# A change to a kernel

A Trainium2 kernel in Tile for eight cores. Each change is traced through the code before it is run; then its result is given, and at the end why.

## The inputs

From the reference program:

~~~python
D_MODEL = 2048
BATCH = 1
SEQ = 512
DEPTH = 1
NSA_HEADS = 8
NSA_KV_GROUPS = 2
NSA_HG = NSA_HEADS // NSA_KV_GROUPS
NSA_DK = 128
NSA_WIDTH = NSA_HEADS * NSA_DK
KV_W = NSA_KV_GROUPS * NSA_DK
CMP_BLOCK = 32
CMP_STRIDE = 16
SEL_BLOCK = 64
SEL_TOPN = 16
WINDOW = 512
Q_BLOCK = 128
FORCE = 1e4
NEG = -1e30
RET_HEADS = 4
RET_DK = 256
RET_DV = 256
RET_WIDTH = RET_HEADS * RET_DV
RET_CHUNK = 128
ROPE_BASE = 10000.0
GN_EPS = 1e-6
MIX_WIDTH = NSA_WIDTH + RET_WIDTH
T5_BUCKETS = 32
T5_MAX_DIST = 128
D_FF = 4 * D_MODEL
NORM_EPS = 1e-6
IN_SIZES = [NSA_WIDTH, 6 * KV_W, 3 * NSA_HEADS, RET_HEADS * RET_DK, RET_HEADS * RET_DK, RET_WIDTH, RET_WIDTH]
D_IN = sum(IN_SIZES)
IN_OFFSETS = np.cumsum(IN_SIZES)[:-1].tolist()
kernel_name = "hymba_nsa_retention_sandwich_block"
_drawn_inputs = setup_float32
def setup_float32(seed: int = 0) -> dict:
    key = jax.random.key(0)
    ks = jax.random.split(key, 20)
    f32 = jnp.float32
    def nrm(k, shape, scale):
        return jax.random.normal(k, shape, f32) * scale
    def gain(k):
        return 1.0 + nrm(k, (DEPTH, D_MODEL), 0.05)
    LDK = CMP_BLOCK * NSA_DK
    return {
        "x": nrm(ks[0], (BATCH, SEQ, D_MODEL), 1.0),
        "norm_mix_pre": gain(ks[1]),
        "w_in": nrm(ks[2], (DEPTH, D_MODEL, D_IN), D_MODEL ** -0.5),
        "cmp_pe_k": nrm(ks[3], (DEPTH, CMP_BLOCK, NSA_DK), 0.1),
        "cmp_w1_k": nrm(ks[4], (DEPTH, LDK, NSA_DK), LDK ** -0.5),
        "cmp_b1_k": nrm(ks[5], (DEPTH, NSA_DK), 0.02),
        "cmp_w2_k": nrm(ks[6], (DEPTH, NSA_DK, NSA_DK), NSA_DK ** -0.5),
        "cmp_pe_v": nrm(ks[7], (DEPTH, CMP_BLOCK, NSA_DK), 0.1),
        "cmp_w1_v": nrm(ks[8], (DEPTH, LDK, NSA_DK), LDK ** -0.5),
        "cmp_b1_v": nrm(ks[9], (DEPTH, NSA_DK), 0.02),
        "cmp_w2_v": nrm(ks[10], (DEPTH, NSA_DK, NSA_DK), NSA_DK ** -0.5),
        "t5_bias": nrm(ks[11], (T5_BUCKETS, NSA_HEADS), 0.2),
        "w_out": nrm(ks[12], (DEPTH, MIX_WIDTH, D_MODEL), MIX_WIDTH ** -0.5),
        "norm_mix_post": gain(ks[13]),
        "norm_mlp_pre": gain(ks[14]),
        "w_up": nrm(ks[15], (DEPTH, D_MODEL, D_FF), D_MODEL ** -0.5),
        "w_down": nrm(ks[16], (DEPTH, D_FF, D_MODEL), D_FF ** -0.5),
        "norm_mlp_post": gain(ks[17]),
    }
def setup_float32(seed=0):
    import zlib
    import numpy as np
    out = dict(_drawn_inputs(seed))
    spreads = {}
    factors = {'cmp_pe_k': 8.0, 'cmp_b1_k': 56.422, 'cmp_b1_v': 7.102}
    for name, (base, spread) in spreads.items():
        noise = np.random.default_rng([zlib.crc32(name.encode()), seed]).standard_normal(out[name].shape)
        drawn = base * np.exp(spread * noise) if base else spread * noise
        out[name] = __import__('jax').numpy.asarray(drawn.astype(out[name].dtype))
    for name, factor in factors.items():
        out[name] = (out[name] * factor).astype(out[name].dtype)
    return out
def setup_inputs():
    return {k: jnp.asarray(v).astype(jnp.bfloat16) for k, v in setup_float32(0).items()}
~~~

## The kernel

This version passes the check below.

~~~python
import math
from contextlib import ExitStack
import numpy as np
import ml_dtypes
import concourse.bass as bass
import concourse.tile as tile
from concourse import mybir
from concourse.replica_groups import get_cc_xor_peer_info
from concourse.kernels.custom_comms.operand import DstId, remote_transfer
BF = mybir.dt.bfloat16
F32 = mybir.dt.float32
AF = mybir.ActivationFunctionType
OP = mybir.AluOpType
AX = mybir.AxisListType
W8 = ("core_a", "core_b", "hbm")
GROUPS = [list(range(8))]
D = 2048
KT = 16
def input_shard_spec():
    return {
        "t5_bias": (None, W8),
        "w_up": (None, None, W8),
        "w_down": (None, W8, None),
    }
def _bf(a):
    return np.ascontiguousarray(np.asarray(a, np.float32).astype(ml_dtypes.bfloat16))
def _consts():
    c = {}
    c["ident"] = _bf(np.eye(128))
    c["anti"] = _bf(np.eye(128)[::-1])
    rel = 511 - np.arange(1024)
    n = np.maximum(rel, 0)
    nf = np.maximum(n, 1).astype(np.float32)
    large = 16 + (np.log(nf / np.float32(16)) / np.float32(np.log(8.0)) * np.float32(16)).astype(np.int32)
    bucket = np.where(n < 16, n, np.minimum(large, 31))
    bucket = np.where(rel < 0, 32, bucket)
    c["onehot"] = _bf(np.arange(33)[:, None] == bucket[None, :])
    f = np.arange(128)
    inv = 10000.0 ** (-2.0 * f / 256.0)
    ang = np.arange(512)[None, :] * inv[:, None]
    c["rope"] = _bf(np.concatenate([np.cos(ang), np.sin(ang)], axis=1))
    lg = np.log(1.0 - np.exp2(-5.0 - np.arange(4)))
    diff = np.arange(512)[None, :] - np.arange(128)[:, None]
    c["decay"] = _bf(np.where(diff[None] >= 0, np.exp(np.maximum(diff, 0)[None] * lg[:, None, None]), 0.0) / 16.0)
    sel = np.zeros((128, 2, 32), np.float32)
    for j in range(2):
        for p in range(128):
            sel[p, j, j * 16 + p % 16] = 1.0
    c["sel"] = _bf(sel.reshape(128, 64))
    c["gsum"] = np.ascontiguousarray((np.arange(128)[:, None] % 16 == np.arange(128)[None, :] % 16).astype(np.float32) / D)
    c["rowok"] = np.ascontiguousarray((np.arange(128) >= 31).astype(np.float32)[:, None])
    return c
def kernel(tc, ins, outs):
    ET = mybir.EngineType
    with tc.manual_schedule(engines={ET.PE, ET.Activation, ET.DVE, ET.Pool, ET.SP}):
        _kernel(tc, ins, outs)
def _kernel(tc, ins, outs):
    nc = tc.nc
    out = outs[0]
    C = _consts()
    T = {k: nc.inline_tensor(v, name="kc_" + k) for k, v in C.items()}
    x = ins["x"]
    w_in = ins["w_in"]
    V = nc.vector
    A = nc.scalar
    G = nc.gpsimd
    MMf = nc.tensor.matmul
    TP = nc.tensor.transpose
    COL = {}
    def open_col(names_dsts):
        cx = tc.collective(replica_groups=GROUPS, shared_outs=[d for _, d in names_dsts], sems=len(names_dsts), stream="main")
        cc = cx.__enter__()
        for i, (n, d) in enumerate(names_dsts):
            COL[n] = (cc, cc.sems[i], d)
        return cx
    def send(name, src, pattern, sizes=None, a2a=False):
        cc, sem, dst = COL[name]
        kw = {"rearrange": pattern} if a2a else {"repeat": pattern, "sizes": sizes}
        inc = cc.remote_dma_broadcast_einops(dst, src, remote_sem=sem, **kw)
        cc.wait_inc(sem, inc, acquire=[dst])
    def send_pair(name, src):
        cc, sem, dst = COL[name]
        for arm in tc.SwitchCoreId([mybir.EngineType.Pool], n=128):
            to = get_cc_xor_peer_info(arm.logical, 1)
            cc.remote_dma(dst, src, remote_sem=sem, pid=to.peer_pid, routing_id=to.peer_routing_id, dma_engine_mask=to.peer_dma_mask)
        cc.wait_inc(sem, 16, acquire=[dst])
    def send_quad(name, src, slots):
        cc, sem, dst = COL[name]
        for arm in tc.SwitchCoreId([mybir.EngineType.Pool], n=128):
            tos = [get_cc_xor_peer_info(arm.logical, i) for i in range(4)]
            cc.remote_dma_fused([remote_transfer(dst_ids=[DstId(rid=to.peer_routing_id, pnc=to.peer_pid) for to in tos], dma_engine_mask=0xFFFF,
                                                 remote_sem=sem.sem, src=src, dsts=[slots[arm.logical % 4]] * 4)])
        cc.wait_inc(sem, 64, acquire=[dst])
    def after(dma, inst):
        tc.add_manual_dep(dma.ins, inst.ins.name, mybir.DependencyInfo(mybir.DependencyClass.Sync, mybir.DependencyReason.DATA), reason="pace the weight loads")
    st = ExitStack()
    with st:
        def pool(name, side=None):
            return tc.sbuf_pool(name=name, bufs=1, side=side, reuse_waits="tile")
        P = st.enter_context(pool("pers"))
        PS = st.enter_context(tc.tile_pool(name="psum", bufs=1, space=bass.MemoryType.PSUM))
        DR = st.enter_context(tc.tile_pool(name="dram", bufs=1, space=bass.MemoryType.DRAM))
        def mm():
            return PS.tile([128, 512], F32, name="mm", tag="mm", bufs=5)
        def trp(shape):
            return PS.tile(shape, BF, name="tr", tag="tr", bufs=2)
        def acc():
            return PS.tile([128, 512], F32, name="acc", tag="acc", bufs=1)
        def cp(eng, o, i):
            if eng is A:
                return A.copy(o, i)
            return eng.tensor_copy(o, i)
        warm = P.tile([128, 512], BF, name="warm")
        V.memset(warm[:], 0.0)
        eps = P.tile([128, 1], F32, name="eps")
        V.memset(eps[:], 1e-6)
        eps2 = P.tile([128, 1], F32, name="eps2")
        A.activation(eps2[:], eps[:], AF.Copy)
        ident = P.tile([128, 128], BF, name="ident")
        anti = P.tile([128, 128], BF, name="anti")
        sel = P.tile([128, 64], BF, name="sel")
        gsum = P.tile([128, 128], F32, name="gsum")
        mhalf = P.tile([128, 4], F32, name="mhalf")
        V.memset(mhalf[:], -0.5)
        wup = [P.tile([128, KT, 256], BF, name=f"wup{f}") for f in range(3)]
        wout = P.tile([128, 2, D], BF, name="wout")
        gains = {n: P.tile([128, 256], BF, name=n) for n in ("norm_mix_post", "norm_mlp_pre", "norm_mlp_post")}
        gpost, gmlp, gfin = gains["norm_mix_post"], gains["norm_mlp_pre"], gains["norm_mlp_post"]
        xs = P.tile([128, 4, 256], BF, name="xs")
        x1 = P.tile([128, 4, 256], F32, name="x1")
        ysc = [P.tile([128, 4, 512], BF, name=f"ysc{i}", tag="y", bufs=4) for i in range(4)]
        rs = [P.tile([128, D], BF, name=f"rs{t}") for t in range(4)]
        xst = ExitStack()
        X = xst.enter_context(pool("xch"))
        rb = X.tile([128, 512], F32, name="rb")
        rst = ExitStack()
        R = rst.enter_context(pool("proj", side="right"))
        xtst = ExitStack()
        XT = xtst.enter_context(pool("xtp"))
        gpre16 = R.tile([16, 128], BF, name="gpre16")
        S = nc.sync
        S.dma_start(out=gpre16[:], in_=ins["norm_mix_pre"][0, :].rearrange("(k p) -> k p", p=128))
        S.dma_start(out=ident[:], in_=T["ident"][:, :])
        xt = XT.tile([128, 4, D], BF, name="xt")
        xo = XT.tile([128, 1024], BF, name="xo")
        for t in range(4):
            S.dma_start(out=xt[:, t, 0:1024], in_=x[0, t * 128:(t + 1) * 128, 0:1024])
        pid = nc.partition_id()
        hd = pid // 2
        par = pid % 2
        qd = pid % 4
        gsl = pid // 4
        W = {n: R.tile([128, KT, 67 if n == "cmp" else (256 if n == "kq" else 128)], BF, name="w_" + n) for n in ("kv", "kq", "vr", "cmp", "qa", "gr")}
        def wsl(off, n):
            return w_in[0, :, bass.ds(off, n)].rearrange("(k p) c -> p k c", p=128)
        rope = ysc[0][:, 0:2, :].rearrange("p a b -> p (a b)")
        onehot = ysc[0][0:33, 2:4, :].rearrange("p a b -> p (a b)")
        w1 = R.tile([64, 32, 128], BF, name="w1")
        peT = R.tile([64, 32], BF, name="peT")
        tbl = R.tile([33, 1], BF, name="tbl")
        V.memset(tbl[32:33, :], -1e30)
        decay = X.tile([128, 512], BF, name="decay")
        rowok = X.tile([128, 1], F32, name="rowok")
        w2 = X.tile([128, 2, 128], BF, name="w2")
        b1 = X.tile([128, 2], BF, name="b1")
        def load_kq(h):
            S.dma_start(out=W["kq"][:, h * 8:h * 8 + 8, :], in_=w_in[0, h * 1024:(h + 1) * 1024, bass.ds(3608 - 1024 * par + hd * 256, 256)].rearrange("(k p) c -> p k c", p=128))
        load_kq(0)
        for t in range(4):
            S.dma_start(out=xt[:, t, 1024:2048], in_=x[0, t * 128:(t + 1) * 128, 1024:2048])
        for h in range(2):
            S.dma_start(out=xo[h * 64:(h + 1) * 64, :], in_=x[0, bass.ds(pid * 64, 64), h * 1024:(h + 1) * 1024])
        load_kq(1)
        S.dma_start(out=tbl[0:32, :], in_=ins["t5_bias"][:, :], allow_slow_non_contiguous=True)
        S.dma_start(out=onehot, in_=T["onehot"][:, :])
        S.dma_start(out=W["vr"][:], in_=wsl(pid * 128 + 4632, 128))
        S.dma_start(out=rope, in_=T["rope"][:, :])
        pe = R.tile([32, 64], BF, name="pe")
        for i, nm in enumerate("kv"):
            S.dma_start(out=pe[:, i * 32:(i + 1) * 32], in_=ins["cmp_pe_" + nm][0][:, bass.ds(qd * 32, 32)])
        load_kv = S.dma_start(out=W["kv"][:], in_=wsl(qd * 256 + gsl * 128 + 1536, 128))
        S.dma_start(out=anti[:], in_=T["anti"][:, :])
        S.dma_start(out=decay[:], in_=T["decay"][bass.ds(hd, 1), :, :].rearrange("o p c -> (o p) c"))
        S.dma_start(out=rowok[:], in_=T["rowok"][:, :])
        for i, nm in enumerate("kv"):
            S.dma_start(out=w2[:, i, :], in_=ins["cmp_w2_" + nm][0])
            S.dma_start(out=b1[:, i:i + 1], in_=ins["cmp_b1_" + nm][0, :].rearrange("(p o) -> p o", o=1), allow_slow_non_contiguous=True)
        identf = R.tile([128, 128], F32, name="identf")
        onesf = R.tile([128, 128], F32, name="onesf")
        gpref = R.tile([128, KT], F32, name="gpref")
        hT = R.tile([128, KT, 512], BF, name="hT")
        rbs = R.tile([128, 64], F32, name="rbs")
        rb3 = rb[:].rearrange("p (r c) -> p r c", r=8)
        xsrc1 = X.tile([128, 512], BF, name="xsrc1")
        xdst1 = X.tile([128, 4, 512], BF, name="xdst1")
        xsrh = X.tile([128, 62], BF, name="xsrh")
        xdsth = X.tile([128, 8, 62], BF, name="xdsth")
        xsrc2 = X.tile([128, 2, 512], BF, name="xsrc2")
        xdst2 = X.tile([128, 8, 1024], BF, name="xdst2")
        vsrc = X.tile([128, 4, 128], BF, name="vsrc")
        mv = X.tile([128, 4, 2], F32, name="mv")
        pst = X.tile([128, 4, 2], F32, name="pst")
        xpeer = xdst2[:, 0, :]
        col = open_col([("rb", rb3), ("kq", xpeer), ("kv", xdst1[:]), ("st", pst[:]), ("h", xdsth[:])])
        for i in range(8):
            wp = mm()
            MMf(wp[:], lhsT=warm[:, 0:128], rhs=warm[:], start=True, stop=True)
        V.memset(onesf[:], 1.0)
        V.tensor_copy(identf[:], ident[:])
        gp0 = trp([128, 16])
        TP(gp0[:], gpre16[:], ident[0:16, 0:16])
        V.tensor_copy(gpref[:], gp0[:])
        ss = R.tile([128, 1], F32, name="ss")
        hsel = R.tile([128, 64], F32, name="hsel")
        V.tensor_tensor(hsel[:], identf[:, 0:64], identf[:, 64:128], OP.add)
        junk = XT.tile([128, 1024], BF, name="junk")
        ms = R.tile([64, 1], F32, name="ms")
        dgo = R.tile([64, 64], F32, name="dgo")
        rstd = R.tile([128, 4], F32, name="rstd")
        def own1():
            g = mm()
            MMf(g[0:64, 0:1], lhsT=hsel[:], rhs=ss[:], start=True, stop=True)
            V.tensor_scalar(ms[:], g[0:64, 0:1], 1.0 / D, 1e-6, OP.mult, OP.add)
            G.tensor_tensor(ms[:], ms[:], mhalf[0:64, 0:1], OP.pow)
        def own2():
            V.tensor_scalar(dgo[:], identf[0:64, 0:64], ms[:], None, OP.mult)
            g = mm()
            MMf(g[:, 0:64], lhsT=onesf[0:64, :], rhs=dgo[:], start=True, stop=True)
            after(load_kv, V.tensor_copy(rbs[:], g[:, 0:64]))
            send("rb", rbs[:], "R p c -> S p R c")
        def xtr(t, h, eng, b0=0, b1=8, bank="tr"):
            pt = PS.tile([128, 8, 128], BF, name="xtr", tag=bank, bufs=2 if bank == "tr" else 5)
            for k in range(b0, b1):
                TP(pt[:, k, :], xt[:, t, (h * 8 + k) * 128:(h * 8 + k + 1) * 128], ident[:])
            z = slice(h * 8 + b0, h * 8 + b1)
            if eng is not A:
                eng.tensor_tensor(hT[:, z, t * 128:(t + 1) * 128], pt[:, b0:b1, :], gpref[:, z].unsqueeze(2).to_broadcast([128, b1 - b0, 128]), OP.mult)
            else:
                for k in range(b0, b1):
                    A.activation(hT[:, h * 8 + k, t * 128:(t + 1) * 128], pt[:, k, :], AF.Copy, scale=gpref[:, h * 8 + k:h * 8 + k + 1])
        def kqp(ps, k0, k1, c0=0):
            for k in range(k0, k1):
                MMf(ps[:], lhsT=W["kq"][:, k, c0:c0 + 128], rhs=hT[:, k, :], start=(k == 0), stop=(k == KT - 1))
        xtr(0, 0, V)
        xtr(1, 0, A, bank="mm")
        xtr(2, 0, V)
        xtr(3, 0, A, 5, 8, bank="mm")
        xtr(3, 0, V, 0, 5, bank="mm")
        ps_k0 = mm()
        ps_k1 = mm()
        kqp(ps_k0, 0, 3)
        xtr(0, 1, A, bank="mm")
        kqp(ps_k0, 3, 5)
        xtr(1, 1, V)
        kqp(ps_k0, 5, 8)
        xtr(2, 1, V)
        xtr(3, 1, V, bank="mm")
        A.activation(junk[:], xo[:], AF.Square, accum_out=ss[:])
        kqp(ps_k1, 0, 8, 128)
        kqp(ps_k0, 8, 10)
        own1()
        kqp(ps_k0, 10, KT)
        own2()
        kqp(ps_k1, 8, KT, 128)
        xtst.close()
        ast = ExitStack()
        E = ast.enter_context(pool("attn"))
        def proj_part(ps, n, k0, k1, c0=0, m=128):
            for k in range(k0, k1):
                MMf(ps[:m, :], lhsT=W[n][:, k, c0:c0 + m], rhs=hT[:, k, :], start=(k == 0), stop=(k == KT - 1))
        wr = R.tile([1, 1024], BF, name="wr")
        for n in range(2):
            wp = mm()
            MMf(wp[0:1, :], lhsT=tbl[:], rhs=onehot[:, n * 512:(n + 1) * 512], start=True, stop=True)
            A.copy(wr[:, n * 512:(n + 1) * 512], wp[0:1, :])
        wrd = DR.tile([1, 1024], BF, name="wrd")
        tt = X.tile([128, 896], BF, name="tt")
        wap = wrd[:]
        A.dma_start(out=wrd[:], in_=wr[:])
        ps_v = mm()
        def vproj(t):
            for k in range(KT):
                MMf(ps_v[:, t * 128:(t + 1) * 128], lhsT=hT[:, k, t * 128:(t + 1) * 128], rhs=W["vr"][:, k, :], start=(k == 0), stop=(k == KT - 1))
        for t in range(4):
            vproj(t)
        dg = E.tile([128, 4, 128], F32, name="dg")
        G.tensor_tensor(dg[:], rb[:].rearrange("p (t c) -> p t c", t=4), identf[:].unsqueeze(1).to_broadcast([128, 4, 128]), OP.mult)
        for t in range(4):
            A.activation(dg[:, t, :], dg[:, t, :], AF.Copy, accum_out=rstd[:, t:t + 1])
        raw = [ysc[3][:, i, :] for i in range(2)]
        t4 = [ysc[2][:, i, :] for i in range(4)]
        cos, sin = rope[:, 0:512], rope[:, 512:1024]
        V.tensor_tensor(raw[0], ps_k0[:], rb[:], OP.mult)
        V.tensor_tensor(t4[0], raw[0], cos, OP.mult)
        V.tensor_tensor(t4[3], raw[0], sin, OP.mult)
        V.tensor_tensor(raw[1], ps_k1[:], rb[:], OP.mult)
        V.tensor_tensor(t4[1], raw[1], sin, OP.mult)
        V.tensor_tensor(xsrc2[:, 0, :], t4[0], t4[1], OP.subtract)
        V.tensor_tensor(t4[2], raw[1], cos, OP.mult)
        last_kq = V.tensor_tensor(xsrc2[:, 1, :], t4[2], t4[3], OP.add)
        kk_ = ysc[1][:, 0:2, :]
        qq_ = ysc[1][:, 2:4, :]
        comb = ysc[1][:].rearrange("p (s a) c -> p s (a c)", s=2)
        A.copy(comb[:, bass.ds(par, 1), :], xsrc2[:].rearrange("p (o a) b -> p o (a b)", o=1))
        send_pair("kq", xsrc2[:].rearrange("p a b -> p (a b)"))
        after(S.dma_start(out=W["cmp"][:, :, 0:32], in_=wsl(pid * 32 + 1024, 32)), last_kq)
        S.dma_start(out=W["cmp"][:, :, 32:64], in_=wsl(pid * 32 + 1280, 32))
        S.dma_start(out=W["cmp"][:, :, 64:67], in_=wsl(pid * 3 + 2560, 3), allow_slow_non_contiguous=True)
        S.dma_start(out=tt[:], in_=bass.AP(tensor=wap.tensor, offset=wap.offset, ap=[[1, 128], [1, 896]]))
        S.dma_start(out=W["qa"][:], in_=wsl(pid * 128, 128))
        for t in range(4):
            last_v = A.activation(vsrc[:, t, :], ps_v[:, t * 128:(t + 1) * 128], AF.Copy, scale=rstd[:, t:t + 1])
        pp = trp([64, 32])
        TP(pp[:], pe[:], ident[0:32, 0:32])
        A.copy(peT[:], pp[:])
        V.tensor_copy(comb[:, bass.ds(1 - par, 1), :], xpeer.unsqueeze(1))
        ps_kv = mm()
        proj_part(ps_kv, "kv", 0, KT)
        last_kv = V.tensor_tensor(xsrc1[:], ps_kv[:], rb[:], OP.mult)
        send_quad("kv", xsrc1[:], [xdst1[:, u, :] for u in range(4)])
        for i, nm in enumerate("kv"):
            dma = S.dma_start(
                out=w1[i * 32:(i + 1) * 32, :, :],
                in_=ins["cmp_w1_" + nm][0].rearrange("(l d) j -> d l j", d=128)[bass.ds(qd * 32, 32), :, :],
            )
            after(dma, last_kv)
        load_gr = [S.dma_start(out=W["gr"][:, h * 8:h * 8 + 8, :], in_=w_in[0, h * 1024:(h + 1) * 1024, bass.ds(pid * 128 + 5656, 128)].rearrange("(k p) c -> p k c", p=128)) for h in range(2)]
        cmpN = E.tile([128, 4, 67], BF, name="cmpN")
        flat = E.tile([64, 32, 31], BF, name="flat")
        def compress():
            pc_ = trp([64, 512])
            for t in range(4):
                TP(pc_[:, t * 128:(t + 1) * 128], cmpN[:, t, 0:64], ident[:])
            c0 = pc_[:, :]
            srcw = bass.AP(tensor=c0.tensor, offset=c0.offset, ap=[list(c0.ap[0]), [1, 32], [16, 31]])
            V.tensor_tensor(flat[:], srcw, peT[:].unsqueeze(2).to_broadcast([64, 32, 31]), OP.add)
        qT = X.tile([128, 512], BF, name="qT")
        gat = X.tile([128, 4, 3], F32, name="gat")
        vg = E.tile([128, 2, 512], BF, name="vg")
        kvg = xdst1
        def gates():
            A.activation(gat[:], cmpN[:, :, 64:67], AF.Tanh, scale=0.5)
            G.tensor_scalar(gat[:], gat[:], 0.5, 0.5, OP.mult, OP.add)
            G.tensor_tensor(gat[:, 0, 0:1], gat[:, 0, 0:1], rowok[:], OP.mult)
        def vtr():
            pt = trp([128, 2, 512])
            for b in range(2):
                for t in range(4):
                    TP(pt[:, b, t * 128:(t + 1) * 128], kvg[:, 2 * b + 1, t * 128:(t + 1) * 128], ident[:])
            A.copy(vg[:, 0, :], pt[:, 0, :])
            V.tensor_copy(vg[:, 1, :], pt[:, 1, :])
        nmx = E.tile([128, 4, 3], F32, name="nmx")
        sm = E.tile([128, 4, 3], F32, name="sm")
        wb = E.tile([128, 4, 3], F32, name="wb")
        PB, PT = {}, {}
        oT = acc()
        oTa = X.tile([128, 512], BF, name="oTa")
        oTr = X.tile([128, 512], BF, name="oTr")
        def qk(t):
            N = 128 * (t + 1)
            PB[t] = E.tile([128, 2, 512], BF, name="pb", tag="pb", bufs=2)
            pss = []
            for b in range(2):
                ps = mm()
                MMf(ps[:, :N], lhsT=qT[:, t * 128:(t + 1) * 128], rhs=kvg[:, 2 * b, 0:N], start=True, stop=False)
                MMf(ps[:, :N], lhsT=anti[:], rhs=tt[:, 384 - 128 * t:512], start=False, stop=True)
                V.tensor_reduce(nmx[:, t, b + 1:b + 2], ps[:, :N], AX.X, OP.max, negate=True)
                A.activation(PB[t][:, b, :N], ps[:, :N], AF.Exp, bias=nmx[:, t, b + 1:b + 2], accum_out=sm[:, t, b + 1:b + 2])
        def scale(t):
            N = 128 * (t + 1)
            V.reciprocal(wb[:, t, 1:3], sm[:, t, 1:3])
            V.tensor_tensor(wb[:, t, 1:3], wb[:, t, 1:3], gat[:, t, 1:3], OP.mult)
            for b in range(2):
                V.tensor_scalar(PB[t][:, b, :N], PB[t][:, b, :N], wb[:, t, b + 1:b + 2], None, OP.mult)
        def trn(t, eng):
            N = 128 * (t + 1)
            PT[t] = E.tile([128, 2, 512], BF, name="pT", tag="pT", bufs=2)
            pt = trp([128, 2, 512])
            for b in range(2):
                for k in range(t + 1):
                    TP(pt[:, b, k * 128:(k + 1) * 128], PB[t][:, b, k * 128:(k + 1) * 128], ident[:])
            cp(eng, PT[t][:, :, :N], pt[:, :, :N])
        def pv(t):
            if t != 1:
                w_ = 256 if t == 0 else 128
                MMf(oT[:, t * 128:t * 128 + w_], lhsT=warm[:, 0:128], rhs=warm[:, 0:w_], start=True, stop=False)
            for b in range(2):
                for k in range(t + 1):
                    MMf(oT[:, t * 128:(t + 1) * 128], lhsT=vg[:, b, k * 128:(k + 1) * 128], rhs=PT[t][:, b, k * 128:(k + 1) * 128], start=False, stop=False)
        hsum = E.tile([128, 62], F32, name="hsum")
        hb = E.tile([128, 62], F32, name="hb")
        h2_ = E.tile([128, 62], F32, name="h2_")
        gl = E.tile([128, 62], BF, name="gl")
        kc = E.tile([128, 31], BF, name="kc")
        vc = E.tile([31, 128], BF, name="vc")
        pc = E.tile([128, 4, 31], F32, name="pc")
        pcb = E.tile([128, 4, 31], BF, name="pcb")
        pTc = E.tile([31, 512], BF, name="pTc")
        def gelu():
            hg = xdsth[:].rearrange("p (g u) c -> p g c u", g=2)
            V.tensor_reduce(hsum[:], hg[:, bass.ds(gsl, 1), :, :].rearrange("p g c u -> p (g c) u"), AX.X, OP.add)
            V.tensor_tensor(hb[:].rearrange("p (i n) -> p i n", i=2), hsum[:].rearrange("p (i n) -> p i n", i=2),
                            b1[:].unsqueeze(2).to_broadcast([128, 2, 31]), OP.add)
            V.tensor_tensor(h2_[:], hb[:], hb[:], OP.mult)
            V.scalar_tensor_tensor(h2_[:], h2_[:], 1.0 / 0.044715, hb[:], OP.add, OP.mult)
        def gelu2():
            A.activation(h2_[:], h2_[:], AF.Tanh, scale=0.044715 * math.sqrt(2.0 / math.pi))
        def gelu3():
            V.scalar_tensor_tensor(gl[:], h2_[:], 1.0, hb[:], OP.add, OP.mult)
        def cmpkv():
            ps = mm()
            MMf(ps[:, 0:31], lhsT=w2[:, 0, :], rhs=gl[:, 0:31], start=True, stop=True)
            A.activation(kc[:], ps[:, 0:31], AF.Copy, scale=0.5)
            ps = mm()
            MMf(ps[0:31, 0:128], lhsT=gl[:, 31:62], rhs=w2[:, 1, :], start=True, stop=True)
            A.activation(vc[:], ps[0:31, 0:128], AF.Copy, scale=0.5)
        def qkc():
            ps = mm()
            for t in range(4):
                o0 = 415 - 128 * t
                MMf(ps[:, 31 * t:31 * t + 31], lhsT=qT[:, t * 128:(t + 1) * 128], rhs=kc[:], start=True, stop=False)
                MMf(ps[:, 31 * t:31 * t + 31], lhsT=anti[:], rhs=tt[:, o0:o0 + 481:16], start=False, stop=True)
            p3 = ps[:, 0:124].rearrange("p (t n) -> p t n", t=4)
            V.tensor_reduce(nmx[:, :, 0], p3, AX.X, OP.max)
            V.tensor_tensor(pc[:], p3, nmx[:, :, 0:1].to_broadcast([128, 4, 31]), OP.subtract)
            A.activation(pc[:], pc[:], AF.Exp)
        def qkc2():
            V.tensor_reduce(sm[:, :, 0], pc[:], AX.X, OP.add)
            V.reciprocal(wb[:, :, 0], sm[:, :, 0])
            V.tensor_tensor(wb[:, :, 0], wb[:, :, 0], gat[:, :, 0], OP.mult)
            V.tensor_tensor(pcb[:], pc[:], wb[:, :, 0:1].to_broadcast([128, 4, 31]), OP.mult)
        def trnc():
            pt = trp([31, 512])
            for t in range(4):
                TP(pt[:, t * 128:(t + 1) * 128], pcb[:, t, :], ident[:])
            A.copy(pTc[:], pt[:])
        def pvc(t, eng):
            z = slice(0, 256) if t == 1 else slice(t * 128, (t + 1) * 128)
            MMf(oT[:, z], lhsT=vc[:], rhs=pTc[:, z], start=False, stop=True)
            cp(eng, oTa[:, z], oT[:, z])
        sT = [E.tile([128, 512 - 128 * m], BF, name=f"sT{m}") for m in range(4)]
        def rscore(m):
            n = 512 - 128 * m
            ps = mm()
            for f in range(2):
                MMf(ps[:, :n], lhsT=kk_[:, f, m * 128:(m + 1) * 128], rhs=qq_[:, f, m * 128:512], start=(f == 0), stop=(f == 1))
            V.tensor_tensor(sT[m][:], ps[:, :n], decay[:, :n], OP.mult)
        ORB = {}
        rr = E.tile([128, 4], F32, name="rr")
        nb = E.tile([128, 4], F32, name="nb")
        ms2 = E.tile([128, 4, 2], F32, name="ms2")
        ro = E.tile([128, 512], F32, name="ro")
        def rout():
            rp = mm()
            for t in range(4):
                z = slice(t * 128, (t + 1) * 128)
                for m in range(t + 1):
                    MMf(rp[:, z], lhsT=sT[m][:, (t - m) * 128:(t - m + 1) * 128], rhs=vsrc[:, m, :], start=(m == 0), stop=(m == t))
            for t in range(4):
                bst = E.tile([128, 6], F32, name="bst", tag="bst", bufs=4)
                V.bn_stats(bst[:], rp[:, t * 128:(t + 1) * 128])
                V.bn_aggr(mv[:, t, :], bst[:])
            A.copy(ro[:], rp[:])
            send_pair("st", mv[:])
        def rrstd():
            V.tensor_tensor(ms2[:], mv[:], pst[:], OP.add)
            V.tensor_tensor(nb[:], mv[:, :, 0], pst[:, :, 0], OP.subtract)
            V.tensor_tensor(nb[:], nb[:], nb[:], OP.mult)
            V.tensor_scalar(nb[:], nb[:], 0.25, 1e-6, OP.mult, OP.add)
            V.scalar_tensor_tensor(rr[:], ms2[:, :, 1], 0.5, nb[:], OP.mult, OP.add)
            G.tensor_tensor(rr[:], rr[:], mhalf[:, 0:4], OP.pow)
        def rrstd2():
            G.tensor_tensor(nb[:], ms2[:, :, 0], rr[:], OP.mult)
            G.tensor_scalar(nb[:], nb[:], -0.5, None, OP.mult)
        def orb(t):
            ORB[t] = E.tile([128, 128], BF, name="orb", tag="orb", bufs=4)
            G.tensor_scalar(ORB[t][:], ro[:, t * 128:(t + 1) * 128], rr[:, t:t + 1], nb[:, t:t + 1], OP.mult, OP.add)
        def rtr(t):
            pt = trp([128, 128])
            TP(pt[:], ORB[t][:], ident[:])
            V.scalar_tensor_tensor(oTr[:, t * 128:(t + 1) * 128], pt[:], 0.5, sg[:, t * 128:(t + 1) * 128], OP.mult, OP.mult)
        def wo(t):
            for n in range(4):
                last = wop(t, n)
            return last
        def wmm(t, n):
            ps = mm()
            MMf(ps[:], lhsT=oTa[:, t * 128:(t + 1) * 128], rhs=wout[:, 0, n * 512:(n + 1) * 512], start=True, stop=False)
            MMf(ps[:], lhsT=oTr[:, t * 128:(t + 1) * 128], rhs=wout[:, 1, n * 512:(n + 1) * 512], start=False, stop=True)
            return ps
        def wev(t, n, ps, eng):
            last = cp(eng, y[t][:, n * 512:(n + 1) * 512], ps[:])
            if n == 3:
                send(f"rs{t}", y[t][:], "R (S a) c -> S (R a) c", a2a=True)
            return last
        def wop(t, n, eng=None):
            return wev(t, n, wmm(t, n), eng or (A, V)[n % 2])
        N1 = {}
        def spin(n):
            ps = mm()
            for i in range(n):
                MMf(ps[:], lhsT=warm[:, 0:128], rhs=warm[:], start=True, stop=True)
        def rsum(t):
            ps = mm()
            for q in range(4):
                for e in range(2):
                    MMf(ps[q * 32:(q + 1) * 32, 0:256], lhsT=sel[:, e * 32:(e + 1) * 32],
                        rhs=rs[t][:, (2 * q + e) * 256:(2 * q + e + 1) * 256], start=(e == 0), stop=(e == 1), tile_position=(0, q * 32))
            return ps
        def sq(i, src):
            jk = P.tile([128, 256], BF, name="jk", tag="jk", bufs=1)
            s2 = P.tile([128, 1], F32, name="s2", tag="s2", bufs=4)
            A.activation(jk[:], src, AF.Square, accum_out=s2[:])
            return s2
        def rms_of(s2, eng):
            g = mm()
            MMf(g[:, 0:1], lhsT=gsum[:], rhs=s2[:], start=True, stop=True)
            r = P.tile([128, 1], F32, name="r", tag="r", bufs=4)
            if eng is A:
                A.activation(r[:], g[:, 0:1], AF.Sqrt, bias=eps[:])
            else:
                V.tensor_scalar(r[:], g[:, 0:1], 1e-6, None, OP.add)
                G.tensor_tensor(r[:], r[:], mhalf[:, 0:1], OP.pow)
            return r
        def c1a(t):
            ps = rsum(t)
            tmp = P.tile([128, 256], F32, name="tmp", tag="tmp", bufs=4)
            V.tensor_tensor(tmp[:], ps[:, 0:256], gpost[:], OP.mult)
            s2 = sq(0, ps[:, 0:256])
            N1[t] = (s2, tmp)
        def c1b1(t, eng=A):
            s2, tmp = N1[t]
            N1[t] = (rms_of(s2, eng), tmp)
        def c1b2(t, eng=A):
            r, tmp = N1[t]
            if eng is A:
                V.reciprocal(r[:], r[:])
            V.scalar_tensor_tensor(x1[:, t, :], tmp[:], r[:], xs[:, t, :], OP.mult, OP.add)
            s2 = sq(1, x1[:, t, :])
            V.tensor_tensor(tmp[:], x1[:, t, :], gmlp[:], OP.mult)
            N1[t] = (s2, tmp)
        def c1b(t):
            c1b1(t)
            c1b2(t)
        def c1c2(t, eng=A):
            r, tmp = N1[t]
            if eng is A:
                V.reciprocal(r[:], r[:])
            h2 = P.tile([128, 256], BF, name="h2", tag="h2", bufs=4)
            N1["h2", t] = V.tensor_scalar(h2[:], tmp[:], r[:], None, OP.mult)
            send(f"ag{t}", h2[:], "R (q a) c -> S (R a) q c", {"a": 16})
        def c1c(t):
            c1b1(t)
            c1c2(t)
        def hid():
            for i in range(2):
                hp = mm()
                for l in range(32):
                    MMf(hp[:, 0:31], lhsT=w1[i * 32:(i + 1) * 32, l, :], rhs=flat[i * 32:(i + 1) * 32, l, :], start=(l == 0), stop=(l == 31))
                hl = A.copy(xsrh[:, 31 * i:31 * i + 31], hp[:, 0:31])
            after(load_gr[1], hl)
            send("h", xsrh[:], "R p c -> S p R c")
        rscore(0)
        rscore(1)
        ps_c = mm()
        for t in range(4):
            for k in range(KT):
                MMf(ps_c[:, t * 67:(t + 1) * 67], lhsT=hT[:, k, t * 128:(t + 1) * 128], rhs=W["cmp"][:, k, :], start=(k == 0), stop=(k == KT - 1))
        V.tensor_tensor(cmpN[:], ps_c[:, 0:268].rearrange("p (t c) -> p t c", t=4), rstd[:].unsqueeze(2).to_broadcast([128, 4, 67]), OP.mult)
        rscore(2)
        rscore(3)
        ps_q = mm()
        proj_part(ps_q, "qa", 0, 8)
        compress()
        rout()
        proj_part(ps_q, "qa", 8, 11)
        hid()
        proj_part(ps_q, "qa", 11, KT)
        V.scalar_tensor_tensor(qT[:], ps_q[:], 128 ** -0.5, rb[:], OP.mult, OP.mult)
        gates()
        col.__exit__(None, None, None)
        h2flat = xdst2[:].rearrange("p r c -> p (r c)")
        H2A = [h2flat[:, t * 2048:(t + 1) * 2048].rearrange("p (q c) -> p q c", c=256) for t in range(4)]
        col = open_col([(f"rs{t}", rs[t][:]) for t in range(4)] + [(f"ag{t}", H2A[t]) for t in range(4)])
        vtr()
        qk(0)
        gelu()
        gelu2()
        qk(1)
        gelu3()
        rrstd()
        rrstd2()
        for t in range(4):
            orb(t)
        ps_g = mm()
        proj_part(ps_g, "gr", 0, 8)
        scale(0)
        cmpkv()
        proj_part(ps_g, "gr", 8, 12)
        qkc()
        scale(1)
        trn(0, A)
        proj_part(ps_g, "gr", 12, KT)
        trn(1, A)
        qkc2()
        pv(0)
        trnc()
        gg = ysc[3][:, 2:4, :].rearrange("p a b -> p (a b)").bitcast(F32)
        V.tensor_tensor(gg, ps_g[:], rb[:], OP.mult)
        th = ysc[0][:, 2:4, :].rearrange("p a b -> p (a b)").bitcast(F32)
        A.activation(th, gg, AF.Tanh, scale=0.5)
        pv(1)
        sg = X.tile([128, 512], BF, name="sg")
        V.scalar_tensor_tensor(sg[:], th, 1.0, gg, OP.add, OP.mult)
        pvc(1, A)
        rtr(0)
        rtr(1)
        for i in range(2):
            S.dma_start(out=wout[:, i, :], in_=ins["w_out"][0, bass.ds(pid * 128 + 1024 * i, 128), :])
        rst.close()
        wst = ExitStack()
        WR = wst.enter_context(pool("wlate", side="right"))
        wup.append(WR.tile([128, KT, 256], BF, name="wup3"))
        wdn = WR.tile([128, 8, D], BF, name="wdn")
        def load_up(f):
            r = []
            for kh in range(2):
                r.append(S.dma_start(out=wup[f][:, kh * 8:kh * 8 + 8, :], in_=ins["w_up"][0, kh * 1024:(kh + 1) * 1024, f * 256:(f + 1) * 256].rearrange("(k p) c -> p k c", p=128)))
            return r
        def load_dn(f):
            return S.dma_start(out=wdn[:, f, :], in_=ins["w_down"][0, f * 128:(f + 1) * 128, :])
        load_up(0)
        S.dma_start(out=sel[:], in_=T["sel"][:, :])
        S.dma_start(out=gsum[:], in_=T["gsum"][:, :])
        for n, tl in gains.items():
            gap = ins[n][:, :]
            S.dma_start(out=tl[:], in_=bass.AP(tensor=gap.tensor, offset=gap.offset, ap=[[256, 8], [0, 16], [1, 256]]))
        for q in range(8):
            S.dma_start(out=xs[q * 16:(q + 1) * 16, :, :],
                        in_=x[0].rearrange("(t s a) c -> s a t c", t=4, a=16)[bass.ds(pid, 1), :, :, q * 256:(q + 1) * 256].rearrange("o a t c -> (o a) t c"))
        y = [P.tile([128, D], BF, name=f"y{t}", tag="y", bufs=4) for t in range(4)]
        wo(0)
        y1last = wo(1)
        for dma in load_up(1):
            after(dma, y1last)
        qk(2)
        c1a(0)
        scale(2)
        c1b1(0, G)
        trn(2, A)
        pv(2)
        pvc(2, A)
        rtr(2)
        c1b2(0, G)
        wop(2, 0)
        wop(2, 1)
        c1a(1)
        c1b1(0, G)
        qk(3)
        wop(2, 2)
        wop(2, 3)
        c1b1(1, G)
        c1c2(0, G)
        c1b2(1, G)
        scale(3)
        trn(3, A)
        c1b1(1, G)
        pv(3)
        pvc(3, A)
        rtr(3)
        c1c2(1, G)
        for dma in load_up(2):
            after(dma, N1["h2", 1])
        wo(3)
        ast.close()
        lst = ExitStack()
        L = lst.enter_context(pool("late"))
        h2T = [L.tile([128, KT, 256], BF, name=f"h2T{h}") for h in range(2)]
        def h2tr(t, engs):
            h, j = t // 2, t % 2
            for g2 in range(2):
                pt = trp([128, 8, 128])
                for kk in range(8):
                    k = g2 * 8 + kk
                    TP(pt[:, kk, :], H2A[t][:, k // 2, (k % 2) * 128:(k % 2 + 1) * 128], ident[:])
                r = cp(engs[g2], h2T[h][:, g2 * 8:g2 * 8 + 8, j * 128:(j + 1) * 128], pt[:])
            return r
        uT = [L.tile([128, 8, 256], BF, name=f"uT{h}") for h in range(2)]
        def up(h, f, c0=0, c1=256):
            ps = mm()
            z = slice(c0, c1)
            for k in range(KT):
                MMf(ps[:, z], lhsT=wup[f // 2][:, k, (f % 2) * 128:(f % 2 + 1) * 128], rhs=h2T[h][:, k, z], start=(k == 0), stop=(k == KT - 1))
            rl = L.tile([128, 256], F32, name="rl", tag="rl", bufs=2)
            a = A.activation(rl[:, z], ps[:, z], AF.Relu)
            V.tensor_tensor(uT[h][:, f, z], rl[:, z], ps[:, z], OP.mult)
            if h == 0 and c1 == 256:
                after(load_dn(f), a)
        h2tr(0, (V, A))
        A.activation(eps2[:], eps[:], AF.Sqrt)
        for f in range(3):
            up(0, f, 0, 128)
        lasth = h2tr(1, (V, A))
        for dma in load_up(3):
            after(dma, lasth)
        for f in range(3):
            up(0, f, 128, 256)
        def down(t, n):
            h, j = t // 2, t % 2
            ps = mm()
            for f in range(8):
                MMf(ps[:], lhsT=uT[h][:, f, j * 128:(j + 1) * 128], rhs=wdn[:, f, n * 512:(n + 1) * 512], start=(f == 0), stop=(f == 7))
            if t == 3 and n == 3:
                cp(A, y[t][:, 1536:1792], ps[:, 0:256])
                cp(V, y[t][:, 1792:2048], ps[:, 256:512])
                send("rs3b", y[t][:, 1536:2048], "R (S a) c -> S (R a) c", a2a=True)
                return
            cp((A, V)[n % 2], y[t][:, n * 512:(n + 1) * 512], ps[:])
            if t == 3 and n == 2:
                send("rs3", y[t][:, 0:1536], "R (S a) c -> S (R a) c", a2a=True)
            elif n == 3:
                send(f"rs{t}", y[t][:], "R (S a) c -> S (R a) c", a2a=True)
        def c2a(t):
            ps = rsum(t)
            tmp = P.tile([128, 256], F32, name="tmp", tag="tmp", bufs=4)
            if t == 3:
                s2 = sq(0, ps[:, 0:256])
            V.tensor_tensor(tmp[:], ps[:, 0:256], gfin[:], OP.mult)
            if t < 3:
                s2 = sq(0, ps[:, 0:256])
            N1[t] = (s2, tmp)
        def c2b(t):
            s2, tmp = N1[t]
            r = rms_of(s2, A)
            V.reciprocal(r[:], r[:])
            fo = P.tile([128, 256], BF, name="fo", tag="h2", bufs=4)
            V.scalar_tensor_tensor(fo[:], tmp[:], r[:], x1[:, t, :], OP.mult, OP.add)
            rows = out[0, t * 128:(t + 1) * 128, :].rearrange("p (q c) -> p q c", c=256)
            if t < 3:
                send(f"ag{t}", fo[:], "R (q a) c -> S (R a) q c", {"a": 16})
                S.dma_start(out=rows, in_=H2A[t])
            else:
                send("ag3", fo[0:64, :], "R (q a) c -> S (R a) q c", {"a": 16})
                send("ag3b", fo[64:128, :], "R (q a) c -> S (R a) q c", {"a": 16})
                S.dma_start(out=rows[:, 0:4, :], in_=H2A[t][:, 0:4, :])
                A.dma_start(out=rows[:, 4:8, :], in_=H2A[t][:, 4:8, :])
        c1a(2)
        c1a(3)
        c1b(2)
        up(0, 3)
        c1b(3)
        c1c(2)
        up(0, 4)
        c1c(3)
        up(0, 5)
        up(0, 6)
        up(0, 7)
        h2tr(2, (V, A))
        h2tr(3, (V, A))
        col.__exit__(None, None, None)
        col = open_col([(f"rs{t}", rs[t][:]) for t in range(3)] + [("rs3", rs[3][:, 0:1536]), ("rs3b", rs[3][:, 1536:2048])]
                       + [(f"ag{t}", H2A[t]) for t in range(3)] + [("ag3", H2A[3][:, 0:4, :]), ("ag3b", H2A[3][:, 4:8, :])])
        for f in range(8):
            up(1, f)
        for n in range(4):
            down(0, n)
        for n in range(4):
            down(1, n)
            if n == 1:
                c2a(0)
            if n == 2:
                c2b(0)
        for n in range(4):
            down(2, n)
            if n == 1:
                c2a(1)
            if n == 2:
                c2b(1)
        for n in range(4):
            down(3, n)
            if n == 1:
                c2a(2)
            if n == 2:
                c2b(2)
        c2a(3)
        c2b(3)
        col.__exit__(None, None, None)
        wst.close()
        lst.close()
        xst.close()
~~~

## The check

Each version is built for the chip and then run in the instruction-level simulator with its race detector on. The run must end, and the outputs must be finite and agree with the reference within bounds. A version can fail by a data race, a semaphore race, a deadlock, NaN or inf, wrong values, a read of memory that it has not written, or a refusal by the build. The simulator fills memory that was never written with NaN and refuses most reads of bytes that still belong to an earlier tile. Tile gives a tile its slot at its first write; tiles of one tag take their slots in the order in which the code first writes them, while other ready work may be reordered; a deadlock over slots is found when the kernel is built.

## Change 1, to the kernel above

~~~diff
--- before.py
+++ after.py
@@ -604,7 +604,9 @@
         trn(1, A)
         qkc2()
         pv(0)
+        spin(2)
         trnc()
+        spin(2)
         gg = ysc[3][:, 2:4, :].rearrange("p a b -> p (a b)").bitcast(F32)
         V.tensor_tensor(gg, ps_g[:], rb[:], OP.mult)
         th = ysc[0][:, 2:4, :].rearrange("p a b -> p (a b)").bitcast(F32)
@@ -613,8 +615,10 @@
         sg = X.tile([128, 512], BF, name="sg")
         V.scalar_tensor_tensor(sg[:], th, 1.0, gg, OP.add, OP.mult)
         pvc(1, A)
+        spin(2)
         rtr(0)
         rtr(1)
+        qk(2)
         for i in range(2):
             S.dma_start(out=wout[:, i, :], in_=ins["w_out"][0, bass.ds(pid * 128 + 1024 * i, 128), :])
         rst.close()
@@ -640,38 +644,46 @@
                         in_=x[0].rearrange("(t s a) c -> s a t c", t=4, a=16)[bass.ds(pid, 1), :, :, q * 256:(q + 1) * 256].rearrange("o a t c -> (o a) t c"))
         y = [P.tile([128, D], BF, name=f"y{t}", tag="y", bufs=4) for t in range(4)]
         wo(0)
-        y1last = wo(1)
+        scale(2)
+        wop(1, 0)
+        wop(1, 1)
+        trn(2, A)
+        wop(1, 2)
+        y1last = wop(1, 3)
         for dma in load_up(1):
             after(dma, y1last)
-        qk(2)
-        c1a(0)
-        scale(2)
-        c1b1(0, G)
-        trn(2, A)
         pv(2)
         pvc(2, A)
         rtr(2)
+        qk(3)
+        wop(2, 0, V)
+        c1a(0)
+        wop(2, 1, V)
+        ps22 = wmm(2, 2)
+        c1b1(0, G)
+        ps23 = wmm(2, 3)
+        scale(3)
         c1b2(0, G)
-        wop(2, 0)
-        wop(2, 1)
+        wev(2, 2, ps22, A)
+        wev(2, 3, ps23, V)
         c1a(1)
+        trn(3, V)
         c1b1(0, G)
-        qk(3)
-        wop(2, 2)
-        wop(2, 3)
         c1b1(1, G)
+        spin(3)
         c1c2(0, G)
+        pv(3)
         c1b2(1, G)
-        scale(3)
-        trn(3, A)
-        c1b1(1, G)
-        pv(3)
         pvc(3, A)
         rtr(3)
+        wop(3, 0)
+        c1b1(1, G)
+        wop(3, 1)
         c1c2(1, G)
         for dma in load_up(2):
             after(dma, N1["h2", 1])
-        wo(3)
+        wop(3, 2)
+        wop(3, 3)
         ast.close()
         lst = ExitStack()
         L = lst.enter_context(pool("late"))
@@ -697,7 +709,7 @@
             if h == 0 and c1 == 256:
                 after(load_dn(f), a)
         h2tr(0, (V, A))
-        A.activation(eps2[:], eps[:], AF.Sqrt)
+        A.activation(eps2[:], sm[:, 3, 2:3], AF.Sqrt)
         for f in range(3):
             up(0, f, 0, 128)
         lasth = h2tr(1, (V, A))
~~~

### Trace

1. Hunks in order.
 - a: `spin(2)` before and after `trnc()`. Each takes one `mm` bank; PE only.
 - b: a third `spin(2)` after `pvc(1, A)`, and `qk(2)` moved before `rst.close()`. It touches `mm`, `pb`, `nmx` and `sm`.
 - c: `wo(1)` is unrolled around `scale(2)` and `trn(2, A)`; `pv(2)`, `pvc(2)`, `rtr(2)` and `qk(3)` move.
 - d: tile 2 of the output projection uses V twice, then `wmm`/`wev` with `ps22` and `ps23` held. `scale(3)`, `trn(3, V)` and `pv(3)` move, `spin(3)` is added, and `wo(3)` is split.
 - e: the Sqrt source changes from `eps[:]` to `sm[:, 3, 2:3]`.

2. Hunk a: can the second spin want the bank of `ps_g` before `gg` is computed? The `mm` sequence is `ps_g`, two in `cmpkv`, one in `qkc`, spin, spin. Were it strict rotation over 5, the sixth would take the bank of `ps_g` and wait for V's `gg`. V ahead of `gg` holds `qkc2`, which needs the exponentials of `qkc` and `gat` from `gates()`. All PE work for that precedes the spins, and the last `ps_g` matmul is also earlier. Even then PE waits on V, and V waits on nothing behind the spin. A spin writes zeros into its own tile with `start=True`, so no live accumulation group shares its bank. No cycle.

3. Hunk b: does `qk(2)` read anything missing? It reads `qT`, `kvg` (the tile `xdst1`), `tt` and `anti`, all written before `qk(0)`. `PB[2]` is the third `pb` tile over two slots and takes the slot of `PB[0]`, whose last reader `trn(0, A)` is already issued. N is 384; 384 fp32 take 1536 of 2048 bytes in a bank. `nmx` and `sm` use columns `[:, 2, 1:3]`, disjoint from tiles 0 and 1. `rst.close()` follows, and none of these operands is in R. Closed.

4. Hunk c: `wop(1, 0..3)` selects A, V, A, V as `wo(1)` did, and n=3 sends `rs1`. `y1last` is still the V copy for n=3. `trn(2, A)` reads PB after `scale(2)`. `PT[2]` takes the slot of `PT[0]`, last read by `pv(0)`. `pv(2)` clears the bank's written bits through its zero matmul. The Trainium skill's PSUM page says `first_mm` clears bits over the whole bank and leaves data. Columns 0:256 were already copied out by `pvc(1, A)`, so nothing accumulates there again. `pvc(2)` completes columns 256:384 before `pv(3)` clears again. Closed.

5. `qk(3)`: `PB[3]` takes the slot of `PB[1]`, read by `trn(1)` long before. `PT[3]` takes that of `PT[1]`, read by `pv(1)`. `scale(3)` precedes `trn(3, V)`, and `trn(3, V)` precedes `pv(3)`. V may read PSUM and write bf16 to SBUF.

6. Hunk d, banks: do the held tiles starve `mm`? From `wop(2,1)` the order is its bank, `ps22`, `g` in `c1b1(0)`, `ps23`. The next user is `rsum(1)`, after both `wev` calls. With the `rsum(0)` tile, if it is still being read, these are five, and `mm` has five. The readers of `g` are V and then the power on Pool from `r`; neither waits on `ps23`. Banks suffice.

7. Are all parts of `y[2]` written before its send? n=0 and 1 by V, n=2 by A, n=3 by V; the send is in `wev` for n=3 and reads the whole tile, so Tile orders it after all four. Tile 3 gets n=0,1 and later n=2,3, with its send last. Pool's send order remains rs0, rs1, rs2, ag0, ag1, rs3. Pool waits for rs0 without needing later local work, on every core alike.

8. Norm state: for t=0 the calls are `c1a`, `c1b1`, `c1b2`, `c1b1`, `c1c2`; for t=1 the same, with the second `c1b1(1, G)` now after `wop(3, 0)`. `N1[t]` alternates between (s2, tmp) and (r, tmp) correctly. All pass G, so no reciprocal is mixed with the power. `N1["h2", 1]` exists before `load_up(2)` is tied to it. Closed.

9. Hunk e: who owns the bytes of `sm` at the new read? `sm = E.tile([128, 4, 3], F32, name="sm")` is in the pool `attn`. `ast.close()` runs before `L = lst.enter_context(pool("late"))`, and both are left-side pools above `xch`. So `late` begins where `attn` began. The old source `eps` is in `pers`, which stays open. `h2tr(0, (V, A))` runs before the Sqrt and writes `h2T[0]`, 16 x 256 x 2 = 8192 bytes per partition from the base.

10. Where is `sm`? In declaration order: `dg` 2048, `cmpN` 536 (544 padded), `flat` 1984, `vg` 2048, `nmx` 48 (64 padded). That puts `sm` at 6688, inside the 8192 bytes of `h2T[0]`. 6688/512 is k = 13, column 16. `h2tr(0)` with g2=1 writes k 8..15 for columns 0:128 through A, immediately before the Sqrt on the same queue. The read then meets bf16 activations of another tile.

11. Placement by first write gives a different sum: `dg` 2048, `sT0`..`sT3` 2560, `cmpN` 544, `flat` 1984, `bst` 128, `ro` 2048, `vg` 2048, `nmx` 64, which puts `sm` past 11 KiB, beyond the 8192 bytes of `h2T[0]`. Ahead of the Sqrt only `h2T[0]` of `late` is written. The bytes would still be intact, but the tile is released. The printed lines do not settle which placement holds.

12. Could it be a cycle instead? If the release of `sm` waited for every accessor, including the Sqrt, `h2T[0]` would wait for it while A's copy into `h2T[0]` stands ahead of the Sqrt. That would be a slot deadlock. If the release belongs to the pool's close, the late read simply lands on bytes given up. `eps2` feeds nothing, so output values cannot be damaged either way.

13. Weighing: the schedule moves close on slots, banks and sends. The one access without an owner is `sm[:, 3, 2:3]` after `ast.close()`. The likeliest first failure is a refused read of bytes belonging to another tile, with the deadlock second. A pass remains possible if the late read is tolerated.

Verdict before the run: it reads memory that it has not written, or goes out of bounds (chance of passing: 27 in 100).

### Result

The version deadlocked.

~~~text
concourse.bass_interp.DeadlockException: Deadlock detected!
Core 0, ins I-1533, BassTilePoolBoundary (release boundary of pool attn) from kernel.py::687 deadlocked waiting for instruction I-1561, InstActivation from kernel.py::712 to complete in instruction I-1533
Core 0, ins I-1533, BassTilePoolBoundary (release boundary of pool attn) from kernel.py::687 deadlocked waiting for instruction I-2456, BassTileRelease from test.py::544 to start in instruction I-1533
Core 0, ins I-1534, BassTilePoolBoundary (alloc boundary of pool late) from kernel.py::689 deadlocked waiting for instruction I-1533, BassTilePoolBoundary (release boundary of pool attn) from kernel.py::687 to start in instruction I-1534
Core 0, ins I-1550, InstTensorCopy from kernel.py::112 deadlocked waiting for instruction I-1534, BassTilePoolBoundary (alloc boundary of pool late) from kernel.py::689 to complete in instruction I-1550
Core 0, ins I-1560, InstTensorCopy from kernel.py::111 deadlocked waiting for instruction I-1534, BassTilePoolBoundary (alloc boundary of pool late) from kernel.py::689 to complete in instruction I-1560
Core 0, ins I-1561, InstActivation from kernel.py::712 deadlocked waiting for instruction I-1560, InstTensorCopy from kernel.py::111 to start in instruction I-1561
Core 0, ins I-1563, InstMatmult from kernel.py::705 deadlocked waiting for instruction I-1550, InstTensorCopy from kernel.py::112 to complete in instruction I-1563
Core 0, ins I-1563, InstMatmult from kernel.py::705 deadlocked waiting for instruction I-1534, BassTilePoolBoundary (alloc boundary of pool late) from kernel.py::689 to complete in instruction I-1563
Core 0, ins I-1564, InstMatmult from kernel.py::705 deadlocked wa
~~~

## Trying a fix

Step 12 found it. I-1561 is the Sqrt at line 712, awaited by the release boundary of pool attn (I-1533, line 687); it waits for A's copy I-1560, which waits for pool late (I-1534). Here the read of `sm` is moved to before `ast.close()`. The message is cut.

~~~diff
--- before.py
+++ after.py
@@ -685,4 +685,5 @@
         wop(3, 2)
         wop(3, 3)
+        A.activation(eps2[:], sm[:, 3, 2:3], AF.Sqrt)
         ast.close()
         lst = ExitStack()
@@ -710,5 +711,4 @@
                 after(load_dn(f), a)
         h2tr(0, (V, A))
-        A.activation(eps2[:], sm[:, 3, 2:3], AF.Sqrt)
         for f in range(3):
             up(0, f, 0, 128)
~~~

The Sqrt now stands ahead of A's copy into `h2T[0]`, and its operand is a sum of exponentials already written by `qk(3)`. The boundary of attn can then clear without anything from late. No tile or byte is added. The remaining risk is a fault in the moved schedule that the deadlock hid, such as the held `ps22` and `ps23` or the Pool order; a recount of five `mm` banks shows no cycle there. Chance of passing: 90 in 100.

The patched version passed the check.

The run confirms that moving the Sqrt above `ast.close()` removes the ring and that the rest of the schedule passes the check; the patched version was not run on a chip. The patch cures the fault for the check and keeps `sm` as the source. It gives up only the Sqrt's place behind `h2tr(0, (V, A))`. Reading a tile of `pers` at the old place would also close it, without the tie to `sm`.

## Why change 1 failed

The rule comes from Tile: the release of a tile depends on all its accessors, including one written after the pool's `close()`. Under `manual_schedule` each listed engine also keeps program order, so on it a late reader must not stand behind a write that needs the closed pool's space. Before the change the Sqrt read `eps[:]`, a tile of `pers`, which stays open, so the Sqrt put no edge on `attn`.

On a chip. The build stops while the instructions are being ordered, so no program exists and nothing reaches a chip.

The trace in hindsight. Step 9 found the right line and owner, and step 12 wrote the exact ring. Step 13 then ranked a refused read first. It assumed, without a check, that the late access might not hold the release. With the release tied to every accessor and the engine order kept by `manual_schedule`, that leaves a cycle and no stale read.

Steps 10 and 11 computed two addresses for `sm`. Neither matters: the message shows the wait at the pool boundary, not at overlapping bytes, so the question that step 11 left open did not need settling.

Step 2 placed two `mm` tiles in `cmpkv` and one in `qkc`, then two spins, which is correct. The patched version keeps the spins and the held tiles on `mm` and passes, which bears out the conclusions of steps 2 and 6.

Step 7 says that Pool waits for `rs0`. Not at `cc.wait_inc` itself, which here only announces the count and holds no engine. The matmuls of `rsum(0)` on PE, which read `rs[0]`, wait for it. The send order that the step gives is right.

To carry over. When an edit redirects an operand to another tile, check that the tile's pool is still open at that line. If it is closed and a new pool has opened on its space, look for anything that the late reader must wait for, on its own engine or through another, and that needs the new pool. Here that is an earlier write on the same engine: the close waits for the late reader, and the reader waits behind that write.
